# A change to a kernel

A Trainium2 kernel in raw Bass. Each change is traced through the code before it is run; then its result is given, and at the end why.

## The inputs

From the reference program:

~~~python
D_MODEL = 1024
BATCH = 1
SEQ = 512
DEPTH = 1
MIX_WIDTH = D_MODEL
HEAD_DIM = 64
ATT_WIDTH = MIX_WIDTH // 2
ATT_HEADS = ATT_WIDTH // HEAD_DIM
IDX_HEADS = 4
IDX_DIM = HEAD_DIM
TOPK_MAX = 256
Q_BLOCK = 128
ROPE_THETA = 10000.0
INDEXER_SCALE = (IDX_HEADS ** -0.5) * (IDX_DIM ** -0.5)
SSD_WIDTH = MIX_WIDTH - ATT_WIDTH
SSD_HEAD_DIM = 64
SSD_HEADS = SSD_WIDTH // SSD_HEAD_DIM
SSD_GROUPS = 2
D_STATE = 64
CONV_WIDTH = 4
CONV_CH = SSD_WIDTH + 2 * SSD_GROUPS * D_STATE
CHUNK = 128
N_GROUPS_MOE = 4
EXPERTS_PER_GROUP = 4
N_EXPERTS = N_GROUPS_MOE * EXPERTS_PER_GROUP
TOP_K_IN_GROUP = 2
EXPERT_FF = 256
ALPHA = (2 * DEPTH) ** 0.25
BETA = (8 * DEPTH) ** -0.25
LN_EPS = 1e-5
IN_SPLIT_SIZES = (ATT_WIDTH, HEAD_DIM, HEAD_DIM, IDX_HEADS * IDX_DIM, IDX_DIM, IDX_HEADS, SSD_WIDTH, CONV_CH, SSD_HEADS)
IN_WIDTH = sum(IN_SPLIT_SIZES)
IN_SPLIT_POINTS = tuple(int(v) for v in np.cumsum(IN_SPLIT_SIZES)[:-1])
BLOCK = 128
EPS = 1e-6
MLA_HEADS = 8
MLA_NOPE = 64
def setup_inputs(seed=0):
    out = dict(first_inputs(seed))
    for name, value in second_inputs(seed + 1).items():
        if name != "x":
            out[name + "_2"] = value
    return out
def setup_inputs(seed=0):
    import zlib
    import numpy as np
    out = dict(_drawn_inputs(seed))
    spreads = {}
    factors = {'conv_b': 2.947,
     'b_route_group': 4.511,
     'b_route_expert': 4.594,
     'norm_attn_2': 4.921,
     'b_gate_2': 14.94,
     'norm_ckv_2': 3.734,
     'q_norm_mla_2': 5.187,
     'k_norm_mla_2': 4.442,
     'q_norm_dil_2': 4.383,
     'k_norm_dil_2': 5.154,
     'b_router_group_2': 19.601,
     'b_router_expert_2': 30.57,
     'norm_ffn_2': 6.447}
    for name, (base, spread) in spreads.items():
        noise = np.random.default_rng([zlib.crc32(name.encode()), seed]).standard_normal(out[name].shape)
        drawn = base * np.exp(spread * noise) if base else spread * noise
        out[name] = jnp.asarray(drawn.astype(out[name].dtype))
    for name, factor in factors.items():
        out[name] = (out[name] * factor).astype(out[name].dtype)
    return out
~~~

## The kernel

This version passes the check below. Parts that the changes do not touch are left out, as marked.

~~~python
from contextlib import ExitStack, nullcontext
import numpy as np
import concourse.bass as bass
from concourse import mybir
F32 = mybir.dt.float32
BF16 = mybir.dt.bfloat16
F32R = mybir.dt.float32r
I32 = mybir.dt.int32
U32 = mybir.dt.uint32
ALU = mybir.AluOpType
ACT = mybir.ActivationFunctionType
AX = mybir.AxisListType.X
P = 128
SEQ = 512
TT = SEQ // P
DM = 1024
KD = DM // P
HD = 64
# ... lines 19 to 24 left out
CONV_W = 4
ALPHA = 2.0 ** 0.25
# ... lines 27 to 32 left out
E1, G1 = 16, 4
E2, G2 = 32, 4
S1, S2 = 96, 64
W_SLOTS = 4
# ... lines 37 to 43 stand in the diff
        ("b_gate", 2 * DM), ("norm_ffn", DM), ("b2", G2 + E2)]
VEC_AT = {}
_at = 0
# ... lines 47 to 67 left out
def constants():
# ... lines 69 to 100 left out
    own = k[:, None] - k[None, :]
# ... lines 102 to 104 left out
class Chain:
    def __init__(self, eng, sem, start=0):
        self.eng, self.sem, self.n = eng, sem, start
# ... lines 108 to 111 left out
class Core:
    def __init__(self, nc, ctx, d):
        self.nc, self.ctx, self.d = nc, ctx, d
        self.uid = 0
        self.held = ExitStack()
        self.held_sems = []
        self.gathered = [0] * (4 + 2 * TT)
        self.w_in = [ctx.enter_context(nc.semaphore(f"weights_in{i}")) for i in range(2)]
        self.chunks_loaded = 0
        self.gather_sems = [ctx.enter_context(nc.semaphore(f"gathered{i}")) for i in range(4 + 2 * TT)]
    def sem(self, name):
        self.uid += 1
        sem = self.held.enter_context(self.nc.semaphore(f"{name}_{self.uid}"))
        self.held_sems.append(sem)
        return sem
    def lasting_sem(self, name):
        return self.ctx.enter_context(self.nc.semaphore(name))
# ... lines 129 to 132 left out
    def sb(self, ctx, name, shape, dt=F32, side="left"):
        return ctx.enter_context(self.nc.sbuf_tensor(name, shape, dt, side=side))
    def ps(self, ctx, name, shape=(P, 512), dt=F32):
        return ctx.enter_context(self.nc.psum_tensor(name, list(shape), dt))
# ... lines 137 to 147 left out
    def load_chunk(self, sp, chunk):
        slot = self.chunks_loaded % 2
# ... lines 150 to 163 left out
def bc(ap, axis, n):
    shape = list(ap.shape)
    shape.insert(axis, n)
    return ap.unsqueeze(axis).broadcast_to(shape)
# ... lines 168 to 199 left out
def transpose_tiles(k, name, src, dst, blocks):
    nc = k.nc
    with ExitStack() as s:
# ... lines 203 to 205 left out
        with nc.Block() as block:
# ... lines 207 to 222 left out
            def _(act):
                for b in range(1, blocks, 2):
                    act.wait_ge(turned, b + 1)
                    w = dst(b).shape[0]
                    act.activation(dst(b), bank[0:w, b % 4, :], ACT.Copy).then_inc(copied[1], 1)
# ... lines 228 to 230 left out
FEW = HD + IDX_HEADS + SSD_HEADS
CONV_BLOCKS = 6
ROPE_BLOCKS = 8
def place_block1(k, ctx):
# ... lines 235 to 239 left out
    k.x1 = k.sb(k.ctx, "x_res", [P, TT, DM])
    k.row_stats = k.sb(k.ctx, "row_stats", [P, TT, 2, 6])
    k.logits = k.sb(k.ctx, "logits", [P, TT, G2 + E2])
    with ExitStack() as over:
        k.w1_over_rows = [k.sb(over, f"e2_w1_{i}", [P, KD * 2 * FF]) for i in (2, 3)]
    k.turned_rows(k.ctx, "xT")
    k.v = k.sb(ctx, "v1", [P, TT, FEW])
    k.ropeT = k.sb(ctx, "ropeT", [P, ROPE_BLOCKS, SEQ])
# ... lines 248 to 254 stand in the diff
def front(k, ctx):
    nc, d = k.nc, k.d
# ... lines 257 to 270 left out
        for tt in tiles:
            ins = dve.max(best[:, tt], scores[tt][:])
        step(ins)
        for tt in tiles:
# ... lines 275 to 278 left out
    with ExitStack() as s:
# ... lines 280 to 292 left out
        consts_in, small_in, vec_in = k.sem("consts_in"), k.sem("small_in"), k.sem("vec_in")
        x_in = [k.sem(f"x_in{i}") for i in range(4)]
# ... lines 295 to 304 left out
        dots, relued, used = k.sem("idx_dots"), k.sem("idx_relued"), k.sem("idx_used")
# ... lines 306 to 310 left out
        with nc.Block() as block:
# ... lines 312 to 336 left out
            def _(pe):
# ... lines 338 to 365 left out
                def sums():
# ... lines 367 to 459 left out
            def _(act):
# ... lines 461 to 491 left out
                for s in range(NB):
# ... lines 493 to 499 left out
                    elif s < CONV0 or s >= LATE0:
# ... lines 501 to 503 left out
                        act.activation(raw[:, r % 2, :], main[s % 4][:], ACT.Copy,
                                       scale=HD ** -0.5 if FIRST[s] < 4 else 1.0).then_inc(raw_ready, 1)
                        act.wait_ge(raw_ready, r + 1)
                        act.sem_inc(main_free, 1)
                    else:
# ... lines 509 to 515 left out
                        act.activation(acc[:, r % 2, :], main[s % 4][:], ACT.Copy,
                                       scale=k.convw[:, r, CONV_W - 1:CONV_W]).then_inc(main_free, 1)
# ... lines 518 to 552 left out
            def _(dve):
# ... lines 554 to 570 left out
                def add_score(u):
# ... lines 572 to 578 left out
                        ins = dve.scalar_tensor_tensor(sc, x, iw[:, tt, h:h + 1], sc, ALU.mult, ALU.add)
                    ins.then_inc(used, 1)
                    dve.wait_ge(used, u + 1)
# ... lines 582 to 588 stand in the diff
                for c in range(1, KD, 2):
                    dve.wait_ge(xh_ready, c + 1)
                    dve.tensor_tensor(k.xl[:, c], xT[:, c], k.xh[:, c].bitcast(F32), ALU.subtract).then_inc(xl_ready[1], 1)
                dve.wait_ge(consts_in, 16)
                dve.wait_ge(vec_in, 32)
# ... lines 594 to 639 left out
def attention(k, name, units, out, lanes=2, stats=None, sync=None, aside=None, retired=None, shared=False, fill=0):
# ... lines 641 to 646 left out
        per = 2 if w == P else 1
        groups.append(dict(first=j, w=w, per=per, seq=[j + lane + lanes * i for lane in range(lanes) for i in range(per)]))
# ... lines 649 to 657 left out
    with ExitStack() as s:
        probs = k.sb(s, f"{name}_probs", [P, NPROB, widest])
        pT = k.sb(s, f"{name}_pT", [P, 2, 512])
        own = stats is None
# ... lines 662 to 835 left out
        ms = k.sb(s2, "ssd_ms", [P, 4, TT])
# ... lines 837 to 957 left out
                    pool.tensor_tensor(At[:, u % 2], bc(k.c("after"), 1, 4), bc(A[:, c, 4 * g:4 * g + 4], 2, P),
                                       ALU.mult).then_inc(at_ready, 1)
# ... lines 960 to 1129 left out
def out_rows(k, name, src, xT, tmp, vecs, loads, router, lg, rows, finished, scale=None, gain_cols=None, early=None, over_rows=None, residual=None):
    nc, x1 = k.nc, k.x1
# ... lines 1132 to 1135 left out
    with ExitStack() as s:
        more = [k.sb(s, f"{name}_more_{x}", [P, 4, 512], F32R) for x in ("hi", "lo")]
# ... lines 1138 to 1145 left out
            k.sem(f"{name}_{n}") for n in ("vec_in", "wr_in", "wr_ready", "hi", "lo", "piece", "done0", "done1", "t_done",
                                           "split_hi", "split_lo", "taken0", "row_ready", "normed", "summed", "ms", "root",
                                           "x_turned", "xT_a", "xT_b", "logits", "step"))
# ... lines 1149 to 1154 left out
        with nc.Block() as block:
# ... lines 1156 to 1291 left out
            def _(dve):
# ... lines 1293 to 1320 left out
                def scaled(tt):
# ... lines 1322 to 1359 left out
def head_rms(k, ctx, name, count, head, then=None):
    H, D = head(0)[0].shape[2:]
    sq = k.sb(ctx, f"{name}_sq", [P, 2, H, D])
    ms, root, total = (k.sb(ctx, f"{name}_{n}", [P, TT, H]) for n in ("ms", "root", "total"))
    def first(dve, step, i):
        x, _, scale = head(i)
# ... lines 1366 to 1372 left out
        x, gain, _ = head(i)
        step(dve.reciprocal(total[:], root[:]))
        for tt in range(TT):
# ... lines 1376 to 1380 left out
def project(k, name, lhsT, chunks, evac, ahead=0, then=(), after=None, turn=None, aside=None, aside_act=None, load=None, ready=0, prefill=False):
# ... lines 1382 to 1390 left out
    with ExitStack() as s:
# ... lines 1392 to 1395 left out
        afters, first, middle, last = after or (0, None, None, None)
        hi_ready, lo_ready, piece_done, done, free, step_d = (
            k.sem(f"{name}_{x}") for x in ("hi", "lo", "piece", "done", "free", "step"))
        with nc.Block() as block:
# ... lines 1400 to 1419 left out
            def _(act):
                for i in range(n):
                    slot, round_ = (q0 + i) % 2, (q0 + i) // 2
# ... lines 1423 to 1491 left out
            def _(dve):
# ... lines 1493 to 1495 left out
                for i in range(n):
# ... lines 1497 to 1503 left out
                    if i < afters:
                        if first:
                            first(dve, step, i).then_inc(first_done, 1)
                        else:
                            dve.sem_inc(first_done, 1)
                        if last:
                            dve.wait_ge(middle_done, i + 1)
                            last(dve, step, i)
                            dve.sem_inc(finished, 1)
def expert_weights(k, name, ctx):
    w1 = [k.sb(ctx, f"{name}_w1_{i}", [P, KD * 2 * FF]) for i in range(W_SLOTS)]
    w2 = [k.sb(ctx, f"{name}_w2_{i}", [P, 2 * DM]) for i in range(W_SLOTS)]
    w1_in, w2_in = ([k.sem(f"{name}_{n}{i}") for i in range(W_SLOTS)] for n in ("w1", "w2"))
    return w1, w2, w1_in, w2_in
def first_loads(sp, weights, slots, w_gu, w_dn):
    w1, w2, w1_in, w2_in = weights
    for e in slots:
        sp.dma_start(w1[e][:], w_gu[e]).then_inc(w1_in[e], 16)
        sp.dma_start(w2[e][:], w_dn[e]).then_inc(w2_in[e], 16)
def route(k, name, E, G, S, lg, ctx, loads, retired, rows, x_in):
# ... lines 1524 to 1536 stand in the diff
        (group_max, group_sum, group_p, first_max, second_max, gap, gap_exp, pair_sum, share, key_max) = (
            k.sb(s, f"{name}_{n}", [P, TT]) for n in ("gmax", "gsum", "gp", "max1", "max2", "gap", "gapexp", "psum",
                                                      "share", "keymax"))
# ... lines 1540 to 1544 left out
        M, ones, before = (k.sb(s, f"{name}_{n}", shape, BF16) for n, shape in (("m", [P, TT, E]), ("ones", [P, P]),
                                                                              ("before", [P, P])))
        full = k.sb(s, f"{name}_full", [P, J])
        above = k.sb(s, f"{name}_above", [P, E, J])
        past = k.sb(s, f"{name}_past", [P, 2, TT, J])
# ... lines 1550 to 1557 stand in the diff
        rbank, totals, tbank, gbank = (k.ps(s, f"{name}_{n}") for n in ("rbank", "totals", "tbank", "gbank"))
        (step_d, diff_ready, exp_ready, m_ready, rank_done, oh_ready, tok_done, bits_ready, xg_ready, tok_ready, hot_ready,
         gates_done) = (
            k.sem(f"{name}_{n}") for n in ("step", "diff", "exp", "mready", "rank", "oh", "tok", "bits", "xg", "tokready",
                                           "hot", "gates"))
        with nc.Block() as block:
# ... lines 1564 to 1568 left out
            def _(pool):
# ... lines 1570 to 1576 left out
                for b in range(2):
                    pool.indirect_dma_start(k.xg[b][:], None, parts, bass.IndirectOffsetOnAxis(
                        ap=k.tok_of[:, b:b + 1], axis=0), bounds_check=GROUPS * SEQ - 1, oob_is_err=False).then_inc(x_in[b], 16)
            @block.tensor
            def _(pe):
# ... lines 1582 to 1590 left out
                for j in range(2 * TT):
                    i, tt = divmod(j, TT)
                    if tt == 0:
                        pe.wait_ge(oh_ready, i + 1)
                    for g in range(GROUPS):
# ... lines 1596 to 1609 stand in the diff
                act.activation(before[:], k.c("before"), ACT.Copy).then_inc(bits_ready, 1)
                act.activation(full[:], k.c("iota")[:, 1:J + 1], ACT.Copy, scale=float(S)).then_inc(bits_ready, 1)
                act.wait_ge(diff_ready, 1)
                act.activation(g_exp[:], g_diff[:], ACT.Exp).then_inc(exp_ready, 1)
                act.wait_ge(diff_ready, 2)
                act.activation(gap_exp[:], gap[:], ACT.Exp).then_inc(exp_ready, 1)
            @block.vector
            def _(dve):
# ... lines 1618 to 1665 left out
                for i in range(2):
                    step(dve.tensor_tensor(hot[:, i], bc(k.c("iota")[:, 0:NT], 1, TT), bc(tile[:, i], 2, NT), ALU.is_equal))
                    step(dve.tensor_tensor(ohj[:, i], hot[:, i], bc(k.c("tok"), 2, NT), ALU.mult))
                    dve.tensor_tensor(ohr[:, i], bc(k.c("iota")[:, 0:S], 1, TT), bc(r[:, i], 2, S),
                                      ALU.is_equal).then_inc(oh_ready, 1)
                dve.wait_ge(tok_done, 1)
                if GROUPS == 1:
                    ins = dve.tensor_scalar(k.tok_of[:], tbank[0:S, 0:NT], float(NO_TOKEN), None, ALU.add)
# ... lines 1674 to 1681 stand in the diff
                step(dve.tensor_copy(k.exp_of[:], tef[:]))
                step(dve.tensor_scalar(k.used[:], cum[0:1, E - 1:E], float(E), None, ALU.add))
                dve.wait_ge(exp_ready, 2)
                step(dve.reduce_sum(group_sum[:], g_exp[:], AX))
# ... lines 1686 to 1711 stand in the diff
        hTh, hTl = ([k.sb(s, f"{name}_hT_{x}{i}", [P, 2 * S], F32R) for i in range(2)] for x in ("hi", "lo"))
        y = [k.sb(s, f"{name}_y{i}", [S, DM]) for i in range(2)]
        xbank = [k.ps(s, f"{name}_xbank{i}") for i in range(2)]
        gbank, ubank = ([k.ps(s, f"{name}_{n}{i}") for i in range(2)] for n in ("gate", "up"))
        ybank = k.ps(s, f"{name}_ybank", (P, 1024))
        turn_banks = xbank, gbank
# ... lines 1718 to 1726 stand in the diff
                tile(0, b, surely)
            with eng.Fori(1, E // R) as i:
                for b in range(R):
                    tile(i, b, surely if b < R - 1 else perhaps)
            def extra(i, b):
                with eng.If(used > R * i + b):
# ... lines 1733 to 1735 left out
        def spare_tiles(eng, extra):
# ... lines 1737 to 1739 left out
            for b in range(NT % R):
                extra(NT // R, b)
        def w2_part(x, b, c, m=None):
            at = 4 * (b % 2) + 2 * c
# ... lines 1744 to 1751 stand in the diff
                used = sp.value_load(k.used[0:1, 0:1], min_val=E, max_val=NT)
                def load(e, i, b):
                    t = R * i + b
                    sp.wait_ge(gu_done, t - (R - 1))
                    sp.dma_start(w1[b][:], w_gu[bass.ds(e, 1)].rearrange("a p n -> (a p) n")).then_inc(w1_in[b], 16)
                    sp.wait_ge(w2_lo, t - (R - 1))
                    sp.dma_start(w2[b][:], w_dn[bass.ds(e, 1)].rearrange("a p n -> (a p) n")).then_inc(w2_in[b], 16)
                def extra(i, b):
                    with sp.If(used > R * i + b):
                        e = sp.value_load(k.exp_of[0:1, bass.ds(R * i + b - E, 1)], min_val=0, max_val=E - 1)
                        load(e, i, b)
# ... lines 1763 to 1768 stand in the diff
                with sp.If(used > E):
                    spare_tiles(sp, extra)
                tail.prefetch(sp)
            @block.gpsimd
            def _(pool):
                used = pool.value_load(k.used[0:1, 0:1], min_val=E, max_val=NT)
                def tile(i, b, more):
                    t = R * i + b
                    if not isinstance(t, int) or t >= 2:
                        pool.wait_ge(x_turned, t - 1)
                        pool.tensor_copy(idx[b % 2][:], k.tok_of[:, bass.ds(t, 1)]).then_inc(idx_ready, 1)
                        pool.wait_ge(idx_ready, t - 1)
# ... lines 1781 to 1791 stand in the diff
                def turn_x(t, b, n):
                    pe.wait_ge(x_in[b % 2], 16 * n + 16)
                    pe.wait_ge(xT_v, t)
                    pe.wait_ge(xT_s, t)
                    pe.sem_inc(x_seen, 1)
# ... lines 1797 to 1807 left out
                def down(t, b):
                    pe.wait_ge(w2_lo, t + 1)
                    pe.wait_ge(hT_ready, t + 1)
                    pe.wait_ge(y_v, t)
                    pe.wait_ge(y_s, t)
# ... lines 1813 to 1817 left out
                    ins.then_inc(y_done, 1)
# ... lines 1819 to 1838 left out
            def _(dve):
# ... lines 1840 to 1842 left out
                def copy_x(t, b):
                    dve.wait_ge(x_turned, t + 1)
                    if not isinstance(t, int) or t >= 2:
                        dve.wait_ge(gu_done, t - 1)
                    dve.tensor_copy(xT[b % 2][:, 0:XH], xbank[0][:, 0:XH]).then_inc(xT_v, 1)
                def take_y(i, b):
# ... lines 1849 to 1855 stand in the diff
                    with more(t + 1):
                        copy_x(t + 1, b + 1)
                    dve.wait_ge(w2_hi, t + 1)
                    dve.tensor_tensor(w2_part(k.xl, b, 0), w2[b][:].rearrange("p (q n) -> p q n", q=4),
                                      w2_part(k.xh, b, 0).bitcast(F32), ALU.subtract).then_inc(w2_lo, 1)
# ... lines 1861 to 1865 left out
                    if not isinstance(t, int) or t >= 2:
                        dve.wait_ge(y_done, t - 1)
# ... lines 1868 to 1877 left out
            def _(act):
                used = act.value_load(k.used[0:1, 0:1], min_val=E, max_val=NT)
                def copy_x(t, b):
                    act.wait_ge(x_turned, t + 1)
                    if not isinstance(t, int) or t >= 2:
                        act.wait_ge(gu_done, t - 1)
                    act.activation(xT[b % 2][:, XH:2 * XH], xbank[1][:, 0:XH], ACT.Copy).then_inc(xT_s, 1)
                def take_y(i, b):
                    t = R * i + b
# ... lines 1887 to 1896 stand in the diff
                    if not isinstance(t, int) or t >= 1:
                        act.wait_ge(hT_ready, t)
                    act.activation(sg[:], gbank[b % 2][:, 0:2 * S], ACT.Silu).then_inc(silu_ready, 1)
                    with more(t + 1):
                        copy_x(t + 1, b + 1)
                    act.wait_ge(w2_in[b], 16 * i + 16)
                    if not isinstance(t, int) or t >= 2:
                        act.wait_ge(y_done, t - 1)
                    act.activation(w2_part(k.xh, b, 0), w2[b][:].rearrange("p (q n) -> p q n", q=4),
                                   ACT.Copy).then_inc(w2_hi, 1)
# ... lines 1907 to 1915 left out
class Slots:
    def __init__(self, E, NT, slots, spares):
        self.of = [t % slots if t < E else (t - E) % spares for t in range(NT)]
        self.turn = [self.of[:t].count(self.of[t]) for t in range(NT)]
        self.last = [max([u for u in range(t) if self.of[u] == self.of[t]], default=None) for t in range(NT)]
def experts_moving(k, name, E, S, x_in, rows, w_gu, w_dn, out, weights, late):
    nc = k.nc
    w1, w2, w1_in, w2_in = weights
    NT, R = most_tiles(E, S), len(w1)
    slot = Slots(E, NT, R, 4)
    GROUPS = P // S
# ... lines 1927 to 1929 left out
    with ExitStack() as s:
# ... lines 1931 to 1934 left out
        hT = k.sb(s, f"{name}_hT", [P, 2 * S])
# ... lines 1936 to 1939 left out
        ybank = [k.ps(s, f"{name}_ybank{i}") for i in range(2)]
        XH = KD * S // 2
        y_out = [k.sem(f"{name}_yout{b}") for b in range(2)]
        (x_turned, xT_v, xT_s, gu_done, silu_ready, prod_ready, h_turned, hT_ready, y_done, y_s) = (
            k.sem(f"{name}_{n}") for n in ("x_turned", "xT_v", "xT_s", "gu", "silu", "prod", "h_turned", "hT", "y_done",
                                           "y_s"))
# ... lines 1946 to 1960 left out
        LATE = 4
# ... lines 1962 to 1965 left out
        sums = out.rearrange("t (m f) -> (t m) f", m=GROUPS)
        with nc.Block() as block:
# ... lines 1968 to 1987 left out
            def _(pool):
                used = pool.value_load(k.used[0:1, 0:1], min_val=E, max_val=NT)
                def put_y(t):
                    pool.wait_ge(y_s, t + 1)
                    if t >= 1:
                        pool.wait_ge(y_out[(t - 1) % 2], 16 * ((t - 1) // 2 + 1))
                    else:
                        pool.wait_ge(k.residual_out, 16 * TT)
                    pool.indirect_dma_start(sums, bass.IndirectOffsetOnAxis(ap=k.tok_of[:, t:t + 1], axis=0), y[t % 2][:],
                                            None, bounds_check=GROUPS * SEQ - 1, oob_is_err=False,
                                            compute_op=ALU.add).then_inc(y_out[t % 2], 16)
# ... lines 1999 to 2097 left out
            def _(act):
                used = act.value_load(k.used[0:1, 0:1], min_val=E, max_val=NT)
                def copy_x(t):
# ... lines 2101 to 2103 left out
                    act.activation(xT[t % 2][:, XH:2 * XH], xbank[1][:, 0:XH], ACT.Copy).then_inc(xT_s, 1)
                def take_y(t):
                    act.wait_ge(y_done, t + 1)
                    if t >= 2:
                        act.wait_ge(y_out[t % 2], 16 * (t // 2))
                    act.activation(y[t % 2][:], ybank[t % 2][0:U, :], ACT.Copy, scale=k.gate_of[:, t:t + 1]).then_inc(y_s, 1)
                def tile(t, more):
# ... lines 2111 to 2119 left out
                    if more is None:
                        take_y(t)
                    elif isinstance(more, Perhaps):
                        with act.If(used < t + 2):
# ... lines 2124 to 2158 stand in the diff
    def turn(self, pe, banks, idle):
        for tt in range(TT):
            if tt == TT - 1:
# ... lines 2162 to 2171 left out
        for _ in range(count):
            pe.matmul(idle[:], self.k.consts_b[:, 0:P], self.k.consts_b[:, 0:512], start=True, stop=True)
    def roots(self, act, banks):
        m = self.m
        def root(tt):
            act.wait_ge(self.var_ready, tt + 1)
            act.activation(m[:, 1, tt:tt + 1], m[:, 0, tt:tt + 1], ACT.Sqrt).then_inc(self.root, 1)
        def square(tt):
            act.wait_ge(self.x_done, tt + 1)
            act.activation(self.rows[2 * tt], self.k.x1[:, tt, :], ACT.Square, accum_out=m[:, 3, tt:tt + 1]).then_inc(
# ... lines 2182 to 2188 left out
        def high(tt):
# ... lines 2190 to 2192 left out
            for b in range(KD):
                act.activation(self.k.xh[:, b, tt * P:(tt + 1) * P], banks[tt % 2][b // 4][:, b % 4 * P:(b % 4 + 1) * P],
                               ACT.Copy, scale=self.gain[:, b:b + 1]).then_inc(self.hi_ready, 1)
        root(0)
        square(0)
        for tt in range(1, TT):
# ... lines 2199 to 2204 left out
    def add(self, dve, banks):
        k, m = self.k, self.m
        step, x = Chain(dve, self.step_d), k.x1
        def mean_square(tt):
            dve.wait_ge(self.squared, tt + 1)
            dve.tensor_scalar(m[:, 4, tt:tt + 1], m[:, 3, tt:tt + 1], 1.0 / DM, EPS, ALU.mult, ALU.add).then_inc(
# ... lines 2211 to 2214 left out
        def low(tt):
            cols = slice(tt * P, (tt + 1) * P)
            dve.wait_ge(self.hi_ready, KD * (tt + 1))
            for b in range(KD):
                ins = dve.scalar_tensor_tensor(k.xl[:, b, cols], banks[tt % 2][b // 4][:, b % 4 * P:(b % 4 + 1) * P],
# ... lines 2220 to 2232 stand in the diff
            dve.tensor_scalar(m[:, 0, tt:tt + 1], self.mv[:, tt, 1:2], LN_EPS, None, ALU.add).then_inc(self.var_ready, 1)
            if tt == 0:
                dve.wait_ge(self.vec_in, 48)
            step(dve.scalar_tensor_tensor(self.rows[2 * tt], x[:, tt, :], self.mv[:, tt, 0:1], self.vecs[:, 0, :],
# ... lines 2237 to 2239 left out
            dve.wait_ge(self.root, tt + 1)
            step(dve.reciprocal(m[:, 2, tt:tt + 1], m[:, 1, tt:tt + 1]))
            dve.scalar_tensor_tensor(x[:, tt, :], self.rows[2 * tt], m[:, 2, tt:tt + 1], self.vecs[:, 1, :],
                                     ALU.mult, ALU.add).then_inc(self.x_done, 1)
# ... lines 2244 to 2260 left out
def angles(k, dve, step, pi32, pos, work, cos, sin):
# ... lines 2262 to 2265 left out
    ang, turns, over = work
# ... lines 2267 to 2277 left out
def latent_projections(k, v, qT, kT):
# ... lines 2279 to 2286 left out
    with ExitStack() as s:
# ... lines 2288 to 2294 left out
        pi32, pos = k.sb(s, "pos_i", [P, TT], I32), k.sb(s, "pos_f", [P, TT])
# ... lines 2296 to 2324 left out
        with nc.Block() as block:
# ... lines 2326 to 2403 left out
            def _(pool):
# ... lines 2405 to 2415 left out
                C, S = bc(cos[:, 3], 1, 4), bc(sin[:, 3], 1, 4)
# ... lines 2417 to 2425 left out
            def _(act):
                def pieces(i, a, b):
                    slot, round_ = (first_chunk + i) % 2, (first_chunk + i) // 2
# ... lines 2429 to 2607 left out
        order = (3, 2, 1, 0)
        for tt in order:
# ... lines 2610 to 2618 left out
FOLD = 4
# ... lines 2620 to 2623 left out
def dilated_attention(k, ctx):
    nc, d = k.nc, k.d
    NG, NU = len(DIL), TT * 8
    with ExitStack() as s:
# ... lines 2628 to 2642 left out
        for turn, g in enumerate(DIL_ORDER):
            fold = DIL[g][1] > 1
            with ExitStack() as s1:
# ... lines 2646 to 2669 left out
                def store(sp, out_free, g=g):
                    rows = d["folded"][g - 1].rearrange("(l j) n -> l j n", j=FOLD)
# ... lines 2672 to 2684 left out
def merged_branches(k, ctx):
# ... lines 2686 to 2693 left out
    def weights(act):
# ... lines 2695 to 2712 left out
        for tt in range(TT):
# ... lines 2714 to 2722 left out
def second_block(k):
# ... lines 2724 to 2727 left out
    with ExitStack() as s:
# ... lines 2729 to 2733 left out
        with ExitStack() as s1:
# ... lines 2735 to 2746 left out
            merge, weights = merged_branches(k, s1)
            project(k, "gates", k.xs_lhs, columns(d["w_gates"], 512), add_bias, ahead=2,
                    then=columns(d["w_o_mla"], 512), after=(4, None, sigmoid, None), aside=merge, aside_act=weights, load=load_bias,
# ... lines 2750 to 2776 left out
        spare = k.w[:, 1 - (k.chunks_loaded - 2) % 2].rearrange("p c n -> p (c n)")
# ... lines 2778 to 2792 left out
    with ExitStack() as s:
# ... lines 2794 to 2797 left out
        weights = w1, w2, w1_in, w2_in
# ... lines 2799 to 2803 left out
        def late(sp):
# ... lines 2805 to 2807 left out
        route(k, "r2", E2, G2, S2, lg, s, rest_of_loads,
              k.retire(), d["rows"], k.gather_sems[2:4])
        w1.append([k.w1_over_consts, k.sb(s, "e2_w1_6b", [P, 3 * 2 * FF])])
        experts_moving(k, "e2", E2, S2, k.gather_sems[2:4], d["rows"], d["gu2"], d["dn2"], d["out"], weights, late)
def first_block(k):
    nc, d = k.nc, k.d
    with ExitStack() as s:
# ... lines 2815 to 2821 left out
        order = (2, 1, 0, 3)
        for tt in order:
# ... lines 2824 to 2830 left out
        def best_of_last(dve, st):
            n = st - (st + 1) // 4
            if st % 4 == 3 or n >= k.best_rounds:
                return
# ... lines 2835 to 2851 stand in the diff
        lg = k.logits[:, :, 0:G1 + E1]
        k.rows_stored = k.lasting_sem("r1_rows_stored")
        free = k.xbcT[:].rearrange("p c n -> p (c n)")
        gain, shift = free[:, 0:DM], free[:, DM:2 * DM]
        out_rows(k, "out1", cat, k.w[:, (k.chunks_loaded - 2) % 2], k.sz[:].rearrange("p (a t) n -> p a (t n)", a=2),
# ... lines 2857 to 2861 left out
    weights = expert_weights(k, "e1", s)
    with s:
# ... lines 2864 to 2871 stand in the diff
        k = Core(nc, ctx, d)
        first_block(k)
        second_block(k)
def lay_out(a):
# ... lines 2876 to 2883 left out
    rows = lambda m: m.reshape(-1, P, m.shape[1]).transpose(1, 0, 2)
    q, kk, vv, iq, ik, iw, z, xbc, dt = np.split(w, np.cumsum([512, 64, 64, 256, 64, 4, 512, 768]), axis=1)
    spare = np.zeros((DM, P - FEW), f)
# ... lines 2887 to 2893 left out
    def expert(wg, wu, wd, groups=1):
        E = wg.shape[0]
# ... lines 2896 to 2919 left out
def kernel(**inputs):
# ... lines 2921 to 2923 left out
    arrays = {f"in_{n}": m for n, m in lay_out(inputs).items()}
    d = {n[3:]: nc.dram_tensor(n, m.shape, mybir.dt.from_np(m.dtype), kind="ExternalInput").ap()
# ... lines 2926 to 2932 stand in the diff
    r = run_bass_kernel_spmd(nc, [arrays], core_ids=[0])
    return r.results[0]["out"].reshape(1, SEQ, DM)
~~~

## The check

Each version is built for the chip and then run in the instruction-level simulator with its race detector on. The run must end, and the outputs must be finite and agree with the reference within bounds. A version can fail by a data race, a semaphore race, a deadlock, NaN or inf, wrong values, a read of memory that it has not written, or a refusal by the build. The simulator fills memory that was never written with NaN and refuses most reads of bytes that still belong to an earlier tile. The race detector takes semaphore waits and drains, with what follows from them, as order. Queue order serves between TensorE's matmuls and transposes, except in the row-tile case below; on another engine it does not order a compute instruction's write after an earlier compute instruction's read, whatever the distance. It also counts as data races, when nothing orders them, two engines on one PSUM bank and 32-partition quadrant, reads included; two matmuls from different row tiles of one tiling mode into one bank and quadrant; and two Pool instructions in which different Q7 cores both read or both write the same 16 partitions, the cores being counted from each operand's start partition. A wait on an engine's compute instruction covers its earlier compute instructions. Most reads of SBUF or PSUM bytes last written under another tensor's name are refused, padding included.

## Change 1, to the kernel above

~~~diff
--- before.py
+++ after.py
@@ -37,7 +37,6 @@
 SLOTS_2 = 7
 def most_tiles(experts, slots):
     return experts + 2 * SEQ // slots
-SLOTS1, SLOTS2 = S1 * most_tiles(E1, S1), S2 * most_tiles(E2, S2)
 VECS = [("dt_bias", 8), ("a_log", 8), ("d_skip", 8), ("ssd_norm_w", 512), ("ln1_g", DM), ("ln1_b", DM),
         ("b1", G1 + E1), ("ln2_g", DM), ("ln2_b", DM), ("norm_attn", DM), ("norm_ckv", 256),
         ("q_norm_mla", 96), ("k_norm_mla", 96), ("q_norm_dil", 192), ("k_norm_dil", 192),
@@ -248,7 +247,6 @@
     k.sz = k.sb(ctx, "z", [P, TT, 512])
     k.xbcT = k.sb(ctx, "xbcT", [P, CONV_BLOCKS, SEQ])
     k.convw = k.sb(ctx, "convw", [P, CONV_BLOCKS, CONV_W + 1])
-    k.blank = k.sb(ctx, "blank", [P, 256])
 FIRST = (14, 7, 5, 6, 8, 9, 10, 11, 12, 13, 4, 0)
 LATER = (1, 2, 3)
 ROPED = 3
@@ -582,7 +580,6 @@
                     if h == IDX_HEADS - 1:
                         diag = scores[tt][:, tt * P:w]
                         step(dve.tensor_tensor(diag, diag, k.cb("causal_b"), ALU.add))
-                dve.memset(k.blank[:], 0.0)
                 dve.memset(padded[:, :, 0:CONV_W - 1], 0.0).then_inc(pad_zero, 1)
                 dve.wait_ge(wh_ready, 1)
                 dve.tensor_tensor(w_l[:, 0], w_t[:, 0], w_h[:, 0].bitcast(F32), ALU.subtract).then_inc(first_low, 1)
@@ -1524,13 +1521,11 @@
     nc = k.nc
     PG, NT, W = E // G, most_tiles(E, S), G + E
     J = -(-SEQ // S) - 1
-    k.gate = k.sb(ctx, f"{name}_gate", [P, 2, TT])
-    k.slot = k.sb(ctx, f"{name}_slot", [P, 2, TT], U32)
     GROUPS = 2 if 2 * S == P else 1
     k.tok_of = k.sb(ctx, f"{name}_tok_of", [GROUPS * S, NT], U32)
     parts = rows.rearrange("t (m f) -> (t m) f", m=GROUPS)
     k.xg = [k.sb(ctx, f"{name}_xg{i}", [GROUPS * S, DM // GROUPS]) for i in range(2)]
-    k.gate_of = k.sb(ctx, f"{name}_gate_of", [P, NT]) if GROUPS == 2 else None
+    k.gate_of = k.sb(ctx, f"{name}_gate_of", [GROUPS * S, NT])
     k.exp_of = k.sb(ctx, f"{name}_exp_of", [1, NT - E], I32)
     k.used = k.sb(ctx, f"{name}_used", [1, 1], I32)
     with ExitStack() as s:
@@ -1550,8 +1545,8 @@
         extra, cum, base, zero = (k.sb(s, f"{name}_{n}", [P, E]) for n in ("extra", "cum", "base", "zero"))
         cmp = k.sb(s, f"{name}_cmp", [1, NT - E, E])
         tef = k.sb(s, f"{name}_tef", [1, NT - E])
-        pos, q, over, tile, own, r, slotf = (k.sb(s, f"{name}_{n}", [P, 2, TT]) for n in ("pos", "q", "over", "tile",
-                                                                                         "own", "r", "slotf"))
+        pos, q, over, tile, own, r, gate = (k.sb(s, f"{name}_{n}", [P, 2, TT]) for n in ("pos", "q", "over", "tile",
+                                                                                        "own", "r", "gate"))
         ohr = k.sb(s, f"{name}_ohr", [P, 2, TT, S])
         ohj = k.sb(s, f"{name}_ohj", [P, 2, TT, NT])
         hot = k.sb(s, f"{name}_hot", [P, 2, TT, NT])
@@ -1596,14 +1591,13 @@
                         ins = pe.matmul(tbank[g * S:(g + 1) * S, 0:NT], ohr[:, i, tt, :], ohj[:, i, tt, :], start=(j == 0),
                                         stop=(j == 2 * TT - 1))
                 ins.then_inc(tok_done, 1)
-                if k.gate_of is not None:
-                    pe.wait_ge(hot_ready, 2)
-                    for j in range(2 * TT):
-                        i, tt = divmod(j, TT)
-                        for g in range(GROUPS):
-                            ins = pe.matmul(gbank[g * S:(g + 1) * S, 0:NT], ohr[:, i, tt, :], hot[:, i, tt, :], start=(j == 0),
-                                            stop=(j == 2 * TT - 1))
-                    ins.then_inc(gates_done, 1)
+                pe.wait_ge(hot_ready, 2)
+                for j in range(2 * TT):
+                    i, tt = divmod(j, TT)
+                    for g in range(GROUPS):
+                        ins = pe.matmul(gbank[g * S:(g + 1) * S, 0:NT], ohr[:, i, tt, :], hot[:, i, tt, :], start=(j == 0),
+                                        stop=(j == 2 * TT - 1))
+                ins.then_inc(gates_done, 1)
             @block.scalar
             def _(act):
                 act.activation(ones[:], k.c("ones"), ACT.Copy).then_inc(bits_ready, 1)
@@ -1674,8 +1668,6 @@
                 else:
                     ins = dve.tensor_scalar(k.tok_of[:], tbank[:, 0:NT], float(GROUPS), k.c("row_half"), ALU.mult, ALU.add)
                 ins.then_inc(tok_ready, 1)
-                step(dve.scalar_tensor_tensor(slotf[:], tile[:], float(S), r[:], ALU.mult, ALU.add))
-                step(dve.tensor_copy(k.slot[:], slotf[:]))
                 step(dve.tensor_tensor(cmp[:], bc(k.c("iota")[0:1, 0:NT - E], 2, E), bc(cum[0:1, :], 1, NT - E),
                                        ALU.is_ge))
                 step(dve.reduce_sum(tef[:], cmp[:], AX))
@@ -1686,26 +1678,26 @@
                 step(dve.reciprocal(group_p[:], group_sum[:]))
                 step(dve.tensor_scalar(pair_sum[:], gap_exp[:], 1.0, None, ALU.add))
                 step(dve.reciprocal(share[:], pair_sum[:]))
-                step(dve.tensor_tensor(k.gate[:, 0, :], share[:], group_p[:], ALU.mult))
-                step(dve.tensor_tensor(k.gate[:, 1, :], k.gate[:, 0, :], gap_exp[:], ALU.mult))
-                if k.gate_of is not None:
-                    for i in range(2):
-                        dve.tensor_tensor(hot[:, i], hot[:, i], bc(k.gate[:, i], 2, NT), ALU.mult).then_inc(hot_ready, 1)
-                    dve.wait_ge(gates_done, 1)
-                    step(dve.tensor_copy(k.gate_of[:], gbank[:, 0:NT]))
+                step(dve.tensor_tensor(gate[:, 0, :], share[:], group_p[:], ALU.mult))
+                step(dve.tensor_tensor(gate[:, 1, :], gate[:, 0, :], gap_exp[:], ALU.mult))
+                for i in range(2):
+                    dve.tensor_tensor(hot[:, i], hot[:, i], bc(gate[:, i], 2, NT), ALU.mult).then_inc(hot_ready, 1)
+                dve.wait_ge(gates_done, 1)
+                step(dve.tensor_copy(k.gate_of[:], gbank[0:GROUPS * S, 0:NT]))
     retired[0].close()
 class Perhaps:
     def __init__(self, eng, used):
         self.eng, self.used = eng, used
     def __call__(self, t):
         return self.eng.If(self.used > t)
-def experts(k, name, E, S, x_in, rows, w_gu, w_dn, out_rows, weights, late, tail):
+def experts(k, name, E, S, x_in, rows, w_gu, w_dn, sums, weights, late, tail):
     nc = k.nc
     NT, R = most_tiles(E, S), W_SLOTS
     w1, w2, w1_in, w2_in = weights
     with ExitStack() as s:
         xg = k.xg
-        idx = [k.sb(s, f"{name}_idx{i}", [S, 1], U32) for i in range(2)]
+        idx, y_idx = ([k.sb(s, f"{name}_{n}{i}", [S, 1], U32) for i in range(2)] for n in ("idx", "y_idx"))
+        y_gate = [k.sb(s, f"{name}_y_gate{i}", [S, 1]) for i in range(R)]
         xT = [k.sb(s, f"{name}_xT{i}", [P, KD * S]) for i in range(2)]
         sg = k.sb(s, f"{name}_sg", [P, 2 * S])
         prod = k.sb(s, f"{name}_prod", [P, 2 * S])
@@ -1718,9 +1710,9 @@
         XH = KD * S // 2
         y_out = [k.sem(f"{name}_yout{b}") for b in range(2)]
         (idx_ready, idx_seen, x_seen, x_turned, xT_v, xT_s, gate_done, gu_done, silu_ready, hT_ready, y_done, y_v, y_s,
-         w2_hi, w2_lo, step_d) = (
+         w2_hi, w2_lo, step_d, y_idx_ready, y_seen, y_gate_ready) = (
             k.sem(f"{name}_{n}") for n in ("idx", "idx_seen", "x_seen", "x_turned", "xT_v", "xT_s", "gate", "gu", "silu",
-                                           "hT", "y_done", "y_v", "y_s", "w2_hi", "w2_lo", "step"))
+                                           "hT", "y_done", "y_v", "y_s", "w2_hi", "w2_lo", "step", "y_idx", "y_seen", "y_gate"))
         def every_tile(eng, used, tile):
             surely, perhaps = lambda t: nullcontext(), Perhaps(eng, used)
             for b in range(R):
@@ -1744,8 +1736,11 @@
             return x[:, at:at + 4, :] if m is None else x[:, at + m, :]
         def before(i, b):
             return (i, b - 1) if b else (i - 1, R - 1)
+        def earlier(i, b, n):
+            return (i, b - n) if b >= n else (i - 1, b - n + R)
         def pair(i, b):
             return R // 2 * i + b // 2
+        LATE = R
         with nc.Block() as block:
             @block.sync
             def _(sp):
@@ -1763,6 +1758,7 @@
                 sp.wait_ge(x_in[0], 16)
                 first_loads(sp, weights, late, w_gu, w_dn)
                 tail.load(sp)
+                tail.begin(sp)
                 with sp.Fori(1, E // R) as i:
                     for b in range(R):
                         load(R * i + b, i, b)
@@ -1781,11 +1777,33 @@
                         pool.sem_inc(idx_seen, 1)
                         pool.indirect_dma_start(xg[b % 2][:], None, rows, bass.IndirectOffsetOnAxis(
                             ap=idx[b % 2][:], axis=0), bounds_check=SEQ - 1, oob_is_err=False).then_inc(x_in[b % 2], 16)
+                    if not isinstance(t, int) or t >= LATE:
+                        put_y(*earlier(i, b, LATE))
+                    pool.tensor_copy(y_gate[b][:], k.gate_of[:, bass.ds(t, 1)]).then_inc(y_gate_ready, 1)
+                    if isinstance(more, Perhaps):
+                        with pool.If(used < t + 2):
+                            for n in range(LATE - 1, -1, -1):
+                                put_y(*earlier(i, b, n))
+                def put_y(i, b):
+                    t = R * i + b
+                    pool.wait_ge(y_v, t + 1)
+                    pool.sem_inc(y_seen, 1)
+                    pool.wait_ge(y_s, t + 1)
+                    pool.tensor_copy(y_idx[b % 2][:], k.tok_of[:, bass.ds(t, 1)]).then_inc(y_idx_ready, 1)
+                    pool.wait_ge(y_idx_ready, t + 1)
+                    pool.sem_inc(y_seen, 1)
+                    if isinstance(t, int) and t == 0:
+                        pool.wait_ge(tail.begun, 16 * TT)
+                    else:
+                        pool.wait_ge(y_out[(b + 1) % 2], 16 * (R // 2 * i + (b + 1) // 2))
+                        pool.sem_inc(y_seen, 1)
+                    pool.indirect_dma_start(sums, bass.IndirectOffsetOnAxis(ap=y_idx[b % 2][:], axis=0), y[b % 2][:],
+                                            None, bounds_check=SEQ - 1, oob_is_err=False,
+                                            compute_op=ALU.add).then_inc(y_out[b % 2], 16)
                 every_tile(pool, used, tile)
                 pool.wait_ge(y_out[0], 16 * ((used + 1) // 2))
                 pool.wait_ge(y_out[1], 16 * (used // 2))
                 pool.sem_inc(tail.stored, 1)
-                tail.gather(pool)
             @block.tensor
             def _(pe):
                 used = pe.value_load(k.used[0:1, 0:1], min_val=E, max_val=NT)
@@ -1849,7 +1867,8 @@
                     dve.wait_ge(y_done, R * i + b + 1)
                     if not isinstance(i, int) or R * i + b >= 2:
                         dve.wait_ge(y_out[b % 2], 16 * pair(i, b))
-                    dve.tensor_copy(y[b % 2][:, 0:512], ybank[0:S, 0:512]).then_inc(y_v, 1)
+                    dve.wait_ge(y_gate_ready, R * i + b + 1)
+                    dve.tensor_scalar(y[b % 2][:, 0:512], ybank[0:S, 0:512], y_gate[b][:], None, ALU.mult).then_inc(y_v, 1)
                 def tile(i, b, more):
                     t = R * i + b
                     step = one_by_one(t)
@@ -1887,10 +1906,8 @@
                     act.wait_ge(y_done, t + 1)
                     if not isinstance(t, int) or t >= 2:
                         act.wait_ge(y_out[b % 2], 16 * pair(i, b))
-                    act.activation(y[b % 2][:, 512:1024], ybank[0:S, 512:1024], ACT.Copy).then_inc(y_s, 1)
-                    act.wait_ge(y_s, t + 1)
-                    act.wait_ge(y_v, t + 1)
-                    act.dma_start(out_rows[bass.ds(t * S, S), :], y[b % 2][:]).then_inc(y_out[b % 2], 16)
+                    act.wait_ge(y_gate_ready, t + 1)
+                    act.activation(y[b % 2][:, 512:1024], ybank[0:S, 512:1024], ACT.Copy, scale=y_gate[b][:]).then_inc(y_s, 1)
                 def tile(i, b, more):
                     t = R * i + b
                     act.wait_ge(gate_done, t + 1)
@@ -2124,35 +2141,32 @@
                             take_y(t)
                 copy_x(0)
                 every_tile(act, used, tile)
-class CombineAndNorm:
-    def __init__(self, k, name, out_rows, room, scale, vecs, then):
-        self.k, self.out_rows, self.scale, self.then = k, out_rows, scale, then
+class SumsAndNorm:
+    def __init__(self, k, name, sums, room, scale, vecs, then):
+        self.k, self.sums, self.scale, self.then = k, sums, scale, then
         self.rows = [room[j // 4][:, j % 4 * DM:(j % 4 + 1) * DM] for j in range(2 * TT)]
-        self.row_in, self.row_base = k.gather_sems[4:], list(k.gathered[4:])
+        self.begun, self.row_in = k.lasting_sem(f"{name}_begun"), [k.lasting_sem(f"{name}_row{tt}") for tt in range(TT)]
         self.vecs, self.gain, self.mv, self.m = vecs
-        (self.stored, self.scaled, self.used, self.step_d, self.vec_in, self.var_ready, self.root, self.x_done, self.squared,
+        (self.stored, self.scaled, self.step_d, self.vec_in, self.var_ready, self.root, self.x_done, self.squared,
          self.ms_ready, self.root_ms, self.inv_ready, self.h_ready, self.turned, self.hi_ready, self.lo_ready) = (
-            k.sem(f"{name}_{n}") for n in ("stored", "scaled", "used", "step", "vecs", "var", "root", "x", "squared", "ms",
+            k.sem(f"{name}_{n}") for n in ("stored", "scaled", "step", "vecs", "var", "root", "x", "squared", "ms",
                                            "root_ms", "inv", "h", "turned", "hi", "lo"))
         self.store = None
-        for j in range(2 * TT):
-            k.gathered[4 + j] += 16
     def load(self, sp):
         for i, n in enumerate(("ln2_g", "ln2_b")):
             sp.dma_start(self.vecs[:, i, :], self.k.vec(n)).then_inc(self.vec_in, 16)
         sp.dma_start(self.gain[:], self.k.d["attn_gain_t"]).then_inc(self.vec_in, 16)
+    def begin(self, sp):
+        for tt in range(TT):
+            sp.wait_ge(self.scaled, tt + 1)
+            sp.dma_start(self.sums[tt * P:(tt + 1) * P, :], self.k.x1[:, tt, :]).then_inc(self.begun, 16)
     def prefetch(self, sp):
         sp.wait_ge(self.stored, 1)
-        sp.wait_ge(self.row_in[3], self.row_base[3] + 16)
+        for tt in range(TT):
+            sp.dma_start(self.k.x1[:, tt, :], self.sums[tt * P:(tt + 1) * P, :]).then_inc(self.row_in[tt], 16)
         for chunk in self.then:
             self.k.load_chunk(sp, chunk)
         sp.wait_ge(self.vec_in, 48)
-    def gather(self, pool):
-        pool.wait_ge(self.stored, 1)
-        for j in range(2 * TT):
-            tt, i = divmod(j, 2)
-            pool.indirect_dma_start(self.rows[j], None, self.out_rows, bass.IndirectOffsetOnAxis(
-                ap=self.k.slot[:, i, tt:tt + 1], axis=0)).then_inc(self.row_in[j], 16)
     def scale_rows(self, act):
         for tt in range(TT):
             act.activation(self.k.x1[:, tt, :], self.k.x1[:, tt, :], ACT.Copy, scale=self.scale).then_inc(self.scaled, 1)
@@ -2220,13 +2234,7 @@
                                                self.gain[:, b:b + 1], k.xh[:, b, cols].bitcast(F32), ALU.mult, ALU.subtract)
             ins.then_inc(self.lo_ready, 1)
         for tt in range(TT):
-            dve.wait_ge(self.scaled, tt + 1)
-            for i in range(2):
-                j = 2 * tt + i
-                dve.wait_ge(self.row_in[j], self.row_base[j] + 16)
-                dve.scalar_tensor_tensor(x[:, tt, :], self.rows[j], k.gate[:, i, tt:tt + 1], x[:, tt, :],
-                                         ALU.mult, ALU.add).then_inc(self.used, 1)
-                dve.wait_ge(self.used, j + 1)
+            dve.wait_ge(self.row_in[tt], 16)
             for half in range(2):
                 step(row_stats(dve, k.row_stats[:, tt], x[:, tt, :], half))
             step(dve.bn_aggr(self.mv[:, tt, :], k.row_stats[:, tt, :, :].rearrange("p a b -> p (a b)")))
@@ -2835,17 +2843,12 @@
             k.best_round(dve, Chain(dve, bias_step, 2 * n))
             if n == k.best_rounds - 1:
                 k.last_biases(dve).then_inc(bias_ready, 1)
-        blank_out, x_nat_in = k.sem("blank_out"), k.sem("x_nat_in")
+        x_nat_in = k.sem("x_nat_in")
         def load_beside(sp, out_free):
             for chunk in columns(d["w_out"], 512):
                 k.load_chunk(sp, chunk)
             sp.dma_start(k.x1[:], d["x_nat"]).then_inc(x_nat_in, 16)
             sp.wait_ge(x_nat_in, 16)
-            first = min(E1 * S1, E2 * S2)
-            spare = d["slots"][first:, :].rearrange("(n p) (a f) -> n p a f", p=P, f=256)
-            for i in range(spare.shape[0]):
-                sp.dma_start(spare[i], bc(k.blank[:], 1, DM // 256)).then_inc(blank_out, 16)
-            sp.wait_ge(blank_out, 16 * spare.shape[0])
         attention(k, "dsa", units, lambda g: att[:, order[g], :].rearrange("p (h d) -> p h d", h=8),
                   sync=load_beside, aside=best_of_last, retired=retired, shared=True)
         cat = lambda tt, b: att[:, tt, b * P:(b + 1) * P] if b < 4 else k.y[:, tt, (b - 4) * P:(b - 3) * P]
@@ -2864,8 +2867,8 @@
         vecs = (k.sb(s, "ln2_vecs", [P, 2, DM]), k.sb(s, "attn_gain_t", [P, KD]), k.sb(s, "ln2_mv", [P, TT, 2]), k.sb(s, "ln2_m", [P, 7, TT]))
         route(k, "r1", E1, G1, S1, lg, s, lambda sp: first_loads(sp, weights, range(2), d["gu1"], d["dn1"]), retired,
               d["rows"], k.gather_sems[0:2])
-        experts(k, "e1", E1, S1, k.gather_sems[0:2], d["rows"], d["gu1"], d["dn1"], d["slots"][0:SLOTS1, :], weights,
-                range(2, W_SLOTS), CombineAndNorm(k, "c1", d["slots"][0:SLOTS1, :], weights[0][2:4], ALPHA, vecs,
+        experts(k, "e1", E1, S1, k.gather_sems[0:2], d["rows"], d["gu1"], d["dn1"], d["sums"], weights,
+                range(2, W_SLOTS), SumsAndNorm(k, "c1", d["sums"], weights[0][2:4], ALPHA, vecs,
                                                   mla_chunks(d)[0:2]))
 def program(nc, d):
     with ExitStack() as ctx:
@@ -2926,7 +2929,7 @@
          for n, m in arrays.items()}
     d["consts_b"] = d["consts_b"].bitcast(BF16)
     d["rows"] = nc.dram_tensor("token_rows", (SEQ, DM), F32, kind="Internal").ap()
-    d["slots"] = nc.dram_tensor("slot_rows", (max(SLOTS1, SLOTS2), DM), F32, kind="Internal").ap()
+    d["sums"] = nc.dram_tensor("expert_sums", (SEQ, DM), F32, kind="Internal").ap()
     d["folded"] = nc.dram_tensor("folded_rows", (2, SEQ, 528), F32, kind="Internal").ap()
     d["out"] = nc.dram_tensor("out", (SEQ, DM), F32, kind="ExternalOutput").ap()
     program(nc, d)
~~~

### Trace

1. The diff, in order:
- `SLOTS1, SLOTS2` go; `k.blank` and its memset go.
- `route`: `k.gate`, `k.slot`, `slotf` go; a local `gate` [P,2,TT] comes; `k.gate_of` [GROUPS*S, NT] is always built, through `gbank`, `hot_ready`, `gates_done`.
- `experts`: takes `sums`; new `y_idx` (2), `y_gate` (4), `y_idx_ready`, `y_seen`, `y_gate_ready`, `earlier`, `LATE = R`.
- SP gains `tail.begin(sp)`. Pool gains `put_y`, an accumulating scatter into `sums`, and loses `tail.gather`.
- DVE and ACT `take_y` scale by `y_gate[b]`; ACT's store DMA goes.
- `SumsAndNorm`: `begun`, `row_in`; `prefetch` reads `sums` into `x1`; the DVE combine loop shrinks to `dve.wait_ge(self.row_in[tt], 16)`.
- `first_block`: the spare-slot stores and `blank_out` go; DRAM `sums` (512, 1024) replaces `slots`.

2. Removed names. `k.blank` had its reader in `load_beside`, which goes with it. `k.slot` and `k.gate` were read by `gather` and the combine loop, both removed. The printed lines show no stale reader.

3. Gates in `route` with S=96, GROUPS=1, NT = 16 + 1024//96 = 26. Eight matmuls write `gbank[0:96, 0:26]`, start at j=0 and stop at j=7, after `pe.wait_ge(hot_ready, 2)`. DVE increments `hot_ready` once per i, giving 2, then waits `gates_done` 1 and copies `gbank[0:96, 0:26]` into [96, 26]. Shapes agree, and exactly the written rows are read. The rewrite of `hot` follows the `ohj` reads, which `step` closes. For S=64 the copy covers all 128 rows, as before. This closes.

4. `y_gate[b]`: does Pool overwrite it under a reader? At tile t >= 4 `put_y(*earlier(i, b, LATE))` comes first and waits `y_v` and `y_s` at (t-4)+1, so DVE and ACT have both finished `take_y(t-4)`. Trip t=4 gives put 0, t=9 gives put 5. `take_y` waits `y_gate_ready` t+1. The [96,1] fp32 scalar in SBUF is legal for a VectorE scalar and for a ScalarE scale. No fault here.

5. Does the late put stall the pipeline? `take_y(t)` waits for put t-2, which Pool issues in tile t+2. Tile t+2 first waits `x_turned` at t+1, that is tile t turned, and this does not rest on `take_y(t)`. Pool then needs `y_v` t-1, already behind DVE. At the end, used = t+1 makes `used < t + 2` true and puts t-3, t-2, t-1, t are issued; put t-4 was issued in tile t. With used=16 this happens at t=15, where `more` is `perhaps`. At t=7 and 11 the condition is false. No cycle appears.

6. Counts on `y_out`. The wait for the previous put is `16 * (R // 2 * i + (b + 1) // 2)` on `y_out[(b + 1) % 2]`. For put 1: `y_out[0]` >= 16. Put 2: `y_out[1]` >= 16. Put 3: `y_out[0]` >= 32. Put 4 (i=1, b=0): `y_out[1]` >= 32. Each equals the number of puts of that parity so far, so accumulating puts are serialized among themselves. `y_idx[b % 2]` is rewritten for put t after put t-1 has waited for put t-2's DMA. The two semaphore families hold.

7. What holds put 0 behind the base rows? `begin` issues `sp.dma_start(self.sums[...], self.k.x1[...]).then_inc(self.begun, 16)` four times, so `begun` reaches 64. Its only wait is `pool.wait_ge(tail.begun, 16 * TT)`, under `if isinstance(t, int) and t == 0`. Which call gives an integer t of 0?
- The peeled tiles, `tile(0, b, surely)` for b = 0..3, have t = 0..3. The test `t >= LATE` with LATE=4 is false for all, and `surely` is not a `Perhaps`, so they emit no `put_y`.
- The next tiles are in `with eng.Fori(1, E // R) as i:`. There i is a runtime index. b=0 calls `put_y(*earlier(i, 0, 4))`, that is `(i - 1, 0)`. At run time this is put 0 in the trip i=1, but t is `R * (i - 1) + 0`, an expression and no Python int. The `else` branch is emitted: `y_out[1] >= 16 * (2*(i-1) + 0)`, which at i=1 is `>= 0` and passes at once.
- The spare tiles start at i=4, so their puts are never 0.

So the `begun` wait is never emitted anywhere.

8. Could another wait supply the order? Pool has waited on `y_v`, `y_s` and `y_idx_ready`, which come from DVE, ACT and Pool work. Those lead back to weight loads through semaphores of their own. SP issues `begin` before `load(4...)`, but put 0 waits on nothing that follows that load, and issue order alone does not cover completion: the Trainium skill on DMA says that two DMAs, even through the same engine, are not ordered and that only the full completion semaphore shows data landed. It also warns that an accumulate beside another write of the same bytes must wait for the earlier DMA's semaphore. `vec_in` belongs to other DMAs. Nothing in the printed lines orders the four plain writes of `sums` before the scatter-add of put 0, which writes rows of `sums`.

9. The later read back: `prefetch` waits `self.stored`, incremented by Pool after both `y_out` totals. The adds are therefore ordered; the reads of `sums` into `x1` have no wait on `begun` itself. The same missing edge leaves the `x1` reload unordered against `begin` reading `x1`.

10. Other places. `bounds_check=SEQ - 1` with `oob_is_err=False` drops the empty slots. Tokens within one tile belong to one expert, so indices do not repeat. The final wait totals `(used + 1) // 2` and `used // 2` match put counts by parity.

11. Weighing: steps 7 to 9 give an absent wait on every schedule, independent of timing, between plain DRAM stores and accumulating writes to the same rows. Values may well come out right if the stores land early, but the race detector does not take that as order. No build refusal or deadlock was found ahead of it. The forecast is a data race on the DRAM tensor `sums`.

Verdict before the run: it fails with a data race (chance of passing: 4 in 100).

### Result

The version failed with a data race.

~~~text
RaceCondition: Single-core race (core 0)
READ(expert_sums) without proper synchronization with prior op WRITE(expert_sums) that updates c1_begun to 16, but this READ only waited on c1_begun >= 0. Both are SDMA packets (numbered per (queue, engine) ring, over the whole run, in the order their producers registered them): prior is packets on HWDGE queue of SP (qSPDynamicHW) engines 0,1,2,3,4,5,6,7,8,9,10,11,12,13,14,15 (#47 on engine 0); current is packet #5 on SWDGE queue 0 (qPoolDynamic) engine 0: different DMA queues, and nothing but a waited semaphore orders packets across queues. Remedy: wait the earlier DMA's semaphore before issu [cut]
Prior Instruction I-3118 :  SP DMACopy wait:S[c1_scaled_135]>=1 out=[dt.float32@expert_sums_set:[[1024, 128], [1, 1024]]] in=[dt.float32@x_res_set:[[4096, 128], [1, 1024]]] queue=qSPDynamicHW mode=Copy oob_is_err=True cce_op=AluOpType.bypass single_packet=False ant_dge_precooked=True  update:S[c1_begun]+=16
Current Instruction I-3474 :  PL DMACopy out=[dt.float32@expert_sums_set:[[1024, 512], [1, 1024]]] in=[dt.float32@e1_y0_set:[[1024, 96], [1, 1024]], dt.uint32@e1_y_idx0_set:[[1, 96], [1, 1]], R[Pool_val_511_3472]] queue=qPoolDynamic mode=Copy oob_is_err=False cce_op=AluOpType.add single_packet=False ant_dge_precooked=False  update:S[e1_yout0_149]+=16
~~~

## Trying a fix

Step 7 found it: the message's SP store I-3118 is `begin`'s write of `expert_sums`, and Pool's I-3474 is put 0's accumulate, whose wait on `c1_begun` is 0 where `16 * TT` = 64 is needed. Waiting in every `put_y` repairs it and, through `stored`, also orders step 9's reads. The message's remedy is cut.

~~~diff
--- before.py
+++ after.py
@@ -1793,9 +1793,7 @@
                     pool.wait_ge(y_idx_ready, t + 1)
                     pool.sem_inc(y_seen, 1)
-                    if isinstance(t, int) and t == 0:
-                        pool.wait_ge(tail.begun, 16 * TT)
-                    else:
-                        pool.wait_ge(y_out[(b + 1) % 2], 16 * (R // 2 * i + (b + 1) // 2))
-                        pool.sem_inc(y_seen, 1)
+                    pool.wait_ge(tail.begun, 16 * TT)
+                    pool.wait_ge(y_out[(b + 1) % 2], 16 * (R // 2 * i + (b + 1) // 2))
+                    pool.sem_inc(y_seen, 1)
                     pool.indirect_dma_start(sums, bass.IndirectOffsetOnAxis(ap=y_idx[b % 2][:], axis=0), y[b % 2][:],
                                             None, bounds_check=SEQ - 1, oob_is_err=False,
~~~

Each put now waits for all four base stores, and `begun` never falls, so later waits on 64 pass. For put 0 the `y_out` wait is for 0 and harmless. Pool's increment of `stored` then follows the base stores, so `prefetch` may read `sums` and rewrite `x1`. A deadlock would need `scale_rows` to depend on put 0; its call is in a left-out line, but it likely runs early. A second hidden race remains possible. Chance of passing: 80 in 100.

The patched version stopped with an error in the simulator.

~~~text
RuntimeError: Attempt to update semaphore #179 w_o_mla_piece_298 but it's being used by a software dma
~~~

### A second try, on top of the first

The first fault is gone: the race on `expert_sums` no longer shows, and the run goes on until `w_o_mla_piece_298`, a semaphore of a later `project`, is updated. The message says that semaphore #179 is used by a software DMA. `project` takes its semaphores with `k.sem`, as `experts` takes `y_out`; that retirement hands their numbers out again is likely, the lines being left out. Change 1 moved the increments of `y_out` from ACT's hardware-queue store to Pool's accumulating `indirect_dma_start`. The gather semaphores of `x_in` are entered on the outer context and never handed on, and the removed `gather` used them too; in block one only `y_out` lacks this. It has to last as well. `experts_moving` likewise scatters with `k.sem` semaphores, but no later phase follows it.

~~~diff
--- before.py
+++ after.py
@@ -1709,5 +1709,5 @@
         turn_banks = xbank, gbank
         XH = KD * S // 2
-        y_out = [k.sem(f"{name}_yout{b}") for b in range(2)]
+        y_out = [k.lasting_sem(f"{name}_yout{b}") for b in range(2)]
         (idx_ready, idx_seen, x_seen, x_turned, xT_v, xT_s, gate_done, gu_done, silu_ready, hT_ready, y_done, y_v, y_s,
          w2_hi, w2_lo, step_d, y_idx_ready, y_seen, y_gate_ready) = (
~~~

The two scatter semaphores now keep their numbers to the end of the program, so no later engine semaphore can take a number that a software DMA has used. They start at zero and are used only in block one, so every count stays. The new risk is the total: two more semaphores stay taken through block two, beside `begun` and four `row_in`. Faults later in block two are unlikely, since the change leaves most of it alone. Chance of passing: 83 in 100.

The patched version passed the check.

The run confirms both repairs together; only the `begun` wait also ran alone, ending the race. The patched version was not run on a chip. It cures both faults: after put 0 the repeated wait adds no order. It gives up two semaphore numbers through block two. The second message does not name the earlier holder of semaphore #179; that it was one of the `y_out` pair is inferred, and the passing run supports it. Reuse after retirement was a guess at left-out lines, as was "in block one only `y_out` lacks this": printed lines show no other, but many are left out.

## Why change 1 failed

A Python test on `t` chooses what is traced. With `LATE = R` no put is traced in the peeled tiles, so the branch with the `begun` wait is never emitted. Before the change no such wait was needed: each tile stored its own rows of `slots` plainly, and the sum was formed in `x1`, with no base rows in DRAM.

The race hid a second fault. A semaphore that a software DMA has incremented should not be taken over as it is by a later phase for its engines' own updates: the simulator refused that update here. Pool's accumulating scatter made `y_out` such a semaphore, while `k.sem` left its number open to reuse. Before the change a DMA issued from ACT incremented it, and Pool's gathers used the lasting `gather_sems`.

A chip is exposed to the first fault as well. The Trainium skill's DMA page states that another write landing between an accumulate's read and its write is lost, and that the earlier DMA's semaphore must be waited for. How often the timing would hit is not run.

The trace in hindsight. The forecast was right. Step 7 decided it, by asking which call of `put_y` sees a Python 0 and finding none; step 8 excluded another order, and the first message confirms both. The result settles that no build refusal or deadlock came first. Step 9's read of `sums` was not reported separately, and in the patched version the `begun` wait also covers it, through `stored`. Its last sentence, on `x1`, claims more than is shown: `begin` and `prefetch` both use SP's queue with the same 128-partition shape, and within one ring of that queue a later write comes after an earlier read. Step 6 checked the counts on `y_out`, which the patched version keeps, but not whose semaphores they are, so the trace missed the second fault. Step 10's claim that indices in a tile do not repeat rests on routing lines left out.

To carry over. When a wait is chosen by a Python test such as `isinstance(t, int) and t == 0`, and the call is delayed by some tiles, check that the first delayed call is still traced in the peeled part and not in the runtime loop, or else emit the wait without the test. When a DMA moves to the Pool queue, check also that its semaphore is not handed on to a later phase.
